# A change to a kernel

A Trainium2 kernel in raw Bass. Each change is traced through the code before it is run; then its result is given, and at the end why.

## The inputs

From the reference program:

~~~python
D_MODEL = 1024
BATCH = 1
SEQ = 256
DEPTH = 2
D_MIX = D_MODEL
GROUP_W = D_MIX // 4
HEAD_DIM = 64
GLA_HEADS = GROUP_W // HEAD_DIM
GLA_GATE_RANK = 16
GLA_GATE_NORMALIZER = 16.0
GLA_CHUNK = 64
FOX_HEADS = GROUP_W // HEAD_DIM
FOX_BLOCK = 128
SSM_HEADS = GROUP_W // HEAD_DIM
SSM_HEAD_DIM = HEAD_DIM
SSM_GROUPS = 2
SSM_STATE = 128
SSM_CONV = 4
SSM_CHUNK = 128
SSM_XBC = GROUP_W + 2 * SSM_GROUPS * SSM_STATE
SC_GROUPS = 4
SC_CONV = 3
D_FF = 2816
EPS = 1e-6
GLA_COLS = 4 * GROUP_W + GLA_GATE_RANK
FOX_COLS = 3 * GROUP_W + FOX_HEADS
SSM_COLS = GROUP_W + SSM_XBC + SSM_HEADS
SC_COLS = 3 * GROUP_W
IN_COLS = GLA_COLS + FOX_COLS + SSM_COLS + SC_COLS
NSA_HEADS = 8
NSA_KV_HEADS = 2
NSA_GROUP = NSA_HEADS // NSA_KV_HEADS
MOBA_HEADS = 8
MIX_WIDTH = (NSA_HEADS + MOBA_HEADS) * HEAD_DIM
ROT_DIM = HEAD_DIM // 4
ROPE_THETA = 500000.0
CMP_LEN = 32
CMP_STRIDE = 16
CMP_HIDDEN = 256
SLC_BLOCK = 64
SLC_TOPN = 16
WINDOW = 512
MOBA_BLOCK = 256
MOBA_TOPK = 3
def setup_inputs(seed=0):
    out = dict(first_inputs(seed))
    for name, value in second_inputs(seed + 1).items():
        if name != "x":
            out[name + "_2"] = value
    return out
def setup_inputs(seed=0):
    import zlib
    import numpy as np
    out = dict(_drawn_inputs(seed))
    spreads = {}
    factors = {'ffn1_norm': 3.231,
     'gla_b_gate': 3.86,
     'gla_norm': 8.0,
     'fox_b_forget': 2.673,
     'fox_q_norm': 6.02,
     'fox_k_norm': 7.46,
     'fox_out_norm': 4.628,
     'ssm_conv_b': 3.214,
     'ssm_norm': 4.972,
     'sc_out_norm': 5.037,
     'ffn2_norm': 5.89,
     'norm_ffn1_2': 8.0,
     'norm_mix_2': 8.0,
     'pos_ck_2': 8.0,
     'pos_cv_2': 18.985,
     'norm_ffn2_2': 8.0,
     'norm_final_2': 7.847}
    for name, (base, spread) in spreads.items():
        noise = np.random.default_rng([zlib.crc32(name.encode()), seed]).standard_normal(out[name].shape)
        drawn = base * np.exp(spread * noise) if base else spread * noise
        out[name] = jnp.asarray(drawn.astype(out[name].dtype))
    for name, factor in factors.items():
        out[name] = (out[name] * factor).astype(out[name].dtype)
    return out
~~~

## The kernel

This version passes the check below. Parts that the changes do not touch are left out, as marked.

~~~python
from contextlib import ExitStack
import numpy as np
import concourse.bass as bass
from concourse import mybir
F32 = mybir.dt.float32
F32R = mybir.dt.float32r
I32 = mybir.dt.int32
ALU = mybir.AluOpType
ACT = mybir.ActivationFunctionType
AX = mybir.AxisListType.X
P = 128
SEQ, D, FF, DEPTH = 256, 1024, 2816, 2
NT = SEQ // P
KD = D // P
# ... lines 15 to 18 left out
SLOT = 1024
RING = 6
AHEAD = 4
STEPS = FF // P
FFN_SLOTS = 3 * STEPS
CHUNKS1 = 30
WO_SLOTS = KD
# ... lines 26 to 30 left out
MIX2 = CHUNKS + WO_SLOTS
LAYER1 = 2 * FFN_SLOTS + MIX1
LAYER2 = 2 * FFN_SLOTS + MIX2
N_SLOTS = DEPTH * (LAYER1 + LAYER2)
NCMP = 15
# ... lines 36 to 41 stand in the diff
    assert c != NO_SLOT
    return c - (c > NO_SLOT)
IP_BANK1 = [6, 5, 4, 7] + [6 - m % 2 for m in range(4, CHUNKS1 // 2)]
SCORED1, TURNED1 = {21: 0, 22: 1}, {22: 0, 23: 1}
# ... lines 46 to 51 left out
GAIN_AT = {"gla": 0, "fox": 2, "ssd": 4, "sc": 6}
# ... lines 53 to 83 left out
    at, out = 0, {}
# ... lines 85 to 88 left out
CON, CON_W = columns([("ident", P), ("negq", P), ("negT", P), ("glam", P), ("greset", 2 * SEQ),
# ... lines 90 to 96 left out
    def add(self, name, bank, by_slot=None, times=1):
# ... lines 98 to 108 left out
    for T in range(NT):
        for half in range(2):
# ... lines 111 to 113 left out
    for T in range(NT):
        for half in range(2):
# ... lines 116 to 133 left out
        for name, bank in AFTER1.get(c, ()):
# ... lines 135 to 159 left out
        for at, name, bank in ((HID0_TURNED, ("hidT", 0), 7), (KC_DONE, "kc", 7), (CMP_SCORED, "cmp_st", 7), (CMP_BACK, "cmp_s", 2),
                               (CMP_TURNED, "cmp_pt", 2), (HID1_TURNED, ("hidT", 1), 1), (VC_DONE, "vc", 0),
                               (CMP_WEIGHED, ("cmp_o", 0), 2), (CMP_WEIGHED, ("cmp_o", 1), 3)):
# ... lines 163 to 171 left out
class Layer:
# ... lines 173 to 178 left out
        self.deep = l + blk * DEPTH
# ... lines 180 to 184 left out
    def bank(self, name):
        b, k, _, _ = self.turns.of[name]
        return b, self.l * self.turns.count[b] + (self.blk * DEPTH * TURNS1.count[b] + k)
    def fulls(self, name):
        b, _, k, _ = self.turns.of[name]
# ... lines 190 to 194 left out
    def splits(self, n):
        return self.split0 + n - sum(whole <= n for whole in self.whole) + 1 + RING
    def before(self, n):
        p = self.pos[n] - RING
# ... lines 199 to 205 stand in the diff
        def sem(name):
            return ctx.enter_context(nc.semaphore(name))
        raw = sb("raw", [P, RING, SLOT])
        whi = sb("whi", [P, RING, SLOT], F32R)
        wlo = sb("wlo", [P, RING, SLOT], F32R)
        x = sb("x", [P, NT, D])
        xs = sb("xs", [P, NT, D])
        turned = sb("turned", [P, KD, 2, SEQ], F32R)
        thi, tlo = turned[:, :, 0, :], turned[:, :, 1, :]
        gain = sb("gain", [P, 3 * KD])
        ones = sb("ones", [P, P])
# ... lines 217 to 220 left out
        con = sb("con", [P, CON_W])
# ... lines 222 to 226 left out
        stat = sb("stat", [P, 256])
        mix = sb("mix", [P, MIX_W])
        kept = mix[:, 0:4 * SEQ].rearrange("p (s c n) -> p s c n", s=2, c=2)
        twin = [ctx.enter_context(nc.psum_tensor(f"twin{b}", [P, 1024], F32)) for b in range(4)]
        tiles = [twin[s][:].rearrange("p (c n) -> p c n", c=2) for s in range(2)]
        bank = [twin[b // 2][:, (b % 2) * 512:(b % 2 + 1) * 512] for b in range(8)]
# ... lines 233 to 241 left out
        def carve(fields):
            part, at = {}, 0
# ... lines 244 to 250 left out
            return part
# ... lines 252 to 260 left out
            ("vsw", 512), ("mv", 1024), ("gate", 64), ("hidT", 512), ("hid", 128),
            ("hu", 128), ("hk", 64), ("hv", 128), ("hvr", 256), ("kc", 32), ("vcd", 512), ("cs", 256), ("cpT", 256),
            ("P", 2304), ("pt", 1536), ("nm", 8), ("rowsum", 8), ("fac", 8),
            ("cmx", 16), ("cfac", 16)])
        def m1(name, width):
# ... lines 266 to 272 stand in the diff
        hi_done = sem("hi_done")
        split_done = sem("split_done")
        slot_used = sem("slot_used")
        bank_full = [sem(f"bank_full{b}") for b in range(8)]
        bank_read = [sem(f"bank_read{b}") for b in range(8)]
        sq_done = sem("sq_done")
        ones_set = sem("ones_set")
        thi_done = sem("thi_done")
        lower_done, summed, rooted_done = sem("lower_done"), sem("summed"), sem("rooted_done")
        sg_done = sem("sg_done")
        hf_done = sem("hf_done")
        hhi_done = sem("hhi_done")
        act_own, dve_own = sem("act_own"), sem("dve_own")
        sm_max = sem("sm_max")
        events = {}
        def ev(name):
            if name not in events:
                events[name] = sem(name)
            return events[name]
        def wait_full(eng, L, name):
            b, _, _, by_slot = L.turns.of[name]
            if by_slot is None:
                eng.wait_ge(bank_full[b], L.fulls(name) + 1)
            else:
                eng.wait_ge(slot_used, L.slot0 + (by_slot + 1 + RING))
        def wait_drained(eng, L, name):
            b, k = L.bank(name)
            eng.wait_ge(bank_read[b], k + 2)
        def claim(pe, L, name):
            b, k = L.bank(name)
            pe.wait_ge(bank_read[b], k + 1)
            return bank[b]
        def updated(eng, L, w, T, half):
            if w == 0:
                b, k = L.bank(("R", 0) if (T, half) == (NT - 1, 1) else ("acc", 0, T, half))
                eng.wait_ge(bank_read[b], k + 1)
# ... lines 309 to 314 left out
        def early_ready(eng, L, w, j):
            if w == 1:
                eng.wait_ge(ev("early_lower"), 4 * L.deep + j + 1)
            else:
                wait_drained(eng, L, ("norm", w, j))
        def gain_of(L, w, k):
            return gain[:, w * KD + k:w * KD + k + 1]
# ... lines 322 to 326 left out
        def full(L, name, ins):
            ins.then_inc(bank_full[L.bank(name)[0]], 1)
        def drained(L, name, ins):
            ins.then_inc(bank_read[L.bank(name)[0]], 1)
# ... lines 331 to 358 left out
        layers = [Layer(l, blk) for blk in range(2) for l in range(DEPTH)]
# ... lines 360 to 362 left out
        def _(sp):
            def snap(value):
                return value if isinstance(value, int) else sp.snap(value)
            def load(L, n, i=0):
# ... lines 367 to 369 left out
                if last in L.whole:
                    free = snap(L.slot0 + (last + 1 + RING))
                    sp.wait_ge(slot_used, free)
                else:
                    free = snap(L.splits(last) + RING * i)
                    sp.wait_ge(split_done, free)
                sp.dma_start(raw[:, place, :], w_d[bass.ds(slot, 1)].rearrange("a p n -> (a p) n")).then_inc(s_raw[place], 16)
            def layer(l, blk):
                L = Layer(l, blk)
                mixer = MIX2 if blk else MIX1
                begun = L.deep == 0
# ... lines 381 to 392 stand in the diff
                row = snap(l + 0)
                done = snap(L.slot0 + RING)
                sp.wait_ge(slot_used, done)
                src, width = (par2_d, PAR2_W) if blk else (par1_d, PAR1_W)
                sp.dma_start(par[:, 0:width], src[bass.ds(row, 1)].rearrange("a p n -> (a p) n")).then_inc(s_par, 16)
                for n in range(FFN_SLOTS, FFN_SLOTS + mixer):
                    load(L, n)
                with sp.Fori(0, FFN_SLOTS // RING) as i:
                    for n in range(RING):
                        load(L, FFN_SLOTS + mixer + n, i)
                if L.deep == 2 * DEPTH - 1:
                    mixed = snap(L.slot0 + FFN_SLOTS + mixer + RING)
                    sp.wait_ge(slot_used, mixed)
                    sp.dma_start(last_gain, last_gain_d).then_inc(s_par, 16)
                row = snap(L.deep + 1)
                b, k = L.bank(("norm", 2, KD // 2 - 1))
                used = snap(k + 2)
                sp.wait_ge(bank_read[b], used)
                sp.dma_start(gain[:], gain_d[bass.ds(row, 1)].rearrange("a p n -> (a p) n")).then_inc(s_gain, 16)
# ... lines 412 to 416 left out
            sp.wait_ge(ev("first_ready"), 2)
            sp.dma_start(out_d[:, 0, :], xs[:, 0, :]).then_inc(s_out, 16)
            sp.wait_ge(ev("left_ready"), 1)
            sp.dma_start(out_d[:, NT - 1, 0:LEFT], xs[:, NT - 1, 0:LEFT]).then_inc(s_out, 16)
            sp.wait_ge(s_out, 3 * 16)
            sp.wait_ge(s_gain, 16 * (2 * DEPTH + 1))
            for place in range(RING):
                sp.wait_ge(s_raw[place], 16 * last_uses(place))
        @block.gpsimd
        def _(pool):
            def split_lo(L, n, i=0):
                place, _ = L.raw_use(n)
# ... lines 429 to 440 stand in the diff
                        split_lo(L, n, i + begun)
                for n in range(FFN_SLOTS, FFN_SLOTS + mixer):
                    if n not in L.whole:
                        split_lo(L, n)
# ... lines 445 to 447 left out
            power, v = stat[:, 16:17], stat[:, 24:24 + NT]
            pool.wait_ge(sq_done, 2 * DEPTH * 6 * NT)
            nc.gpsimd.memset(power, -0.5).then_inc(ev("power_set"), 1)
            pool.wait_ge(ev("power_set"), 1)
            for T in range(NT):
                pool.wait_ge(sq_done, 2 * DEPTH * 6 * NT + 2 * T + 2)
                nc.gpsimd.tensor_scalar(v[:, T:T + 1], stat[:, P + T:P + T + 1], stat[:, P + NT + T:P + NT + T + 1], EPS, ALU.add, ALU.add).then_inc(ev("last_mean"), 1)
                pool.wait_ge(ev("last_mean"), T + 1)
                nc.gpsimd.tensor_tensor(stat[:, T:T + 1], v[:, T:T + 1], power, ALU.pow).then_inc(ev("last_root"), 1)
        @block.tensor
        def _(pe):
            def wait_slot(L, n, i=0):
                pe.wait_ge(split_done, L.splits(n) + RING * i)
# ... lines 461 to 475 left out
            def fm_tile(L, n, out, i=0, w=0, ready=None, midway=None, wide=False):
# ... lines 477 to 480 left out
                fm_part(L, n, out, range(KD // 2, KD), w, False, True, ready, wide).then_inc(slot_used, 1)
            def head(L, w, n, first, second, wide=False):
                ready = lambda j: early_ready(pe, L, w, j)
                low, high = range(KD // 2), range(KD // 2, KD)
                wait_slot(L, n)
                fm_part(L, n, first, low, w, True, False, ready, wide)
                x_turned(L, w, 1)
                wait_slot(L, n + 1)
                fm_part(L, n + 1, second, low, w, wide, False, None, wide)
                fm_part(L, n, first, high, w, False, True, ready, wide).then_inc(slot_used, 1)
                fm_part(L, n + 1, second, high, w, False, True, None, wide).then_inc(slot_used, 1)
            def root_spread(L, w, name):
                out = claim(pe, L, name)
                pe.wait_ge(ev("root_ready"), 3 * L.deep + w + 1)
                for T in range(NT):
                    mm = pe.transpose(out[:, T * P:(T + 1) * P], stat[:, T:T + 1].to_broadcast([P, P]), ident)
                full(L, name, mm)
            def tm_half(L, n, out, T):
# ... lines 499 to 501 left out
                for k in range(KD):
# ... lines 503 to 509 left out
                    if T == NT - 1 and k % 4 == 3:
                        mm.then_inc(slot_used, 1)
# ... lines 512 to 533 left out
            def acc_slot(L, n, ahi, alo, acc, first=False, i=0, midway=None):
# ... lines 535 to 540 left out
                mm.then_inc(slot_used, 1)
            def tail(L, slots, acc, next_norm):
                last = slots[-1][0]
                for half in range(2):
                    for n, ahi, alo, inputs_ready in slots:
# ... lines 546 to 550 left out
                        if half == 1:
                            mm.then_inc(slot_used, 1)
                            if n == slots[0][0]:
                                x_turned(*next_norm, 0)
            def last_tail(L, slots, acc):
# ... lines 556 to 560 left out
                        acc_part(L, n, ahi, alo, acc, half, 0, False, n == last)
                for half in range(2):
                    for n, ahi, alo, _ in slots:
                        mm = acc_part(L, n, ahi, alo, acc, half, NT - 1, False, n == last)
# ... lines 565 to 583 stand in the diff
                accs = lambda T, half: ("acc", f, T, half)
                def gate_up(n, s, turn, i=0, midway=None, wide=True):
                    b, k = L.bank(("up", f, s))
                    pe.wait_ge(bank_read[b], k + turn + 1)
                    fm_tile(L, base + n, bank[2 * s], i, 2 * f, midway=midway, wide=wide)
                    fm_tile(L, base + n + 1, bank[2 * s + 1], i, 2 * f, wide=wide)
                def h_ready(step, i=0):
                    b, k = L.bank(("up", f, step % 2))
                    pe.wait_ge(bank_read[b], k + step // 2 + 2 + i)
                def down(n, step, i=0, first=False):
# ... lines 594 to 601 stand in the diff
                    down(7, 1, i)
                    gate_up(8, 1, i + 1, i)
                    down(10, 2, i)
                gate_up(FFN_SLOTS - 7, 0, STEPS // 2 - 1)
                gate_up(FFN_SLOTS - 5, 1, STEPS // 2 - 1, wide=False)
                slots = []
                for n, step, c in ((FFN_SLOTS - 3, STEPS - 3, SEQ), (FFN_SLOTS - 2, STEPS - 2, 0), (FFN_SLOTS - 1, STEPS - 1, 2 * SEQ)):
                    made = lambda step=step: h_ready(step)
                    slots.append((base + n, hhi[:, c:c + SEQ], hlo[:, c:c + SEQ], made))
# ... lines 611 to 614 left out
            def mask_scores(out, mask):
                ends = bass.AP(out.tensor, out.offset, [out.ap[0], (2 * P, 2), (1, P)])
                pe.matmul(ends, identR[:], mask.unsqueeze(1).to_broadcast([P, 2, P]), start=True, stop=False, skip_group_check=True)
            half_rows = lambda h: slice(HD * h, HD * h + HD)
# ... lines 619 to 637 left out
            def early_tile(L, c, n, out):
                if c in (2, 3):
                    fm_tile(L, n, out, w=1, midway=(lambda: root_spread(L, 1, ("R", "mix"))) if c == 2 else None)
                else:
                    fm_tile(L, n, out, ready=(lambda j: wait_drained(pe, L, ("norm", 1, j))) if c == 4 else None)
            def first_mixer(L):
# ... lines 644 to 653 left out
                def gate_logits():
                    out = claim(pe, L, "gla_z")
                    pe.wait_ge(s_par, 16 * L.deep + 16)
# ... lines 657 to 699 left out
                def state_outputs():
# ... lines 701 to 707 left out
                    for t in range(2):
                        c = t * SEQ
                        for e in range(2):
                            h = 2 * t + e
                            pe.matmul(out[half_rows(e), c:c + SEQ], xd[:, h * HD:(h + 1) * HD], Mt[:, h * 384:h * 384 + SEQ], start=(t == 0), stop=False,
                                      skip_group_check=True)
# ... lines 714 to 870 left out
            def second_mixer(L):
# ... lines 872 to 894 left out
                def compress(c, s, n, out):
# ... lines 896 to 899 left out
                    for k in range(4):
                        step = 4 * s + k
                        at, wide = (c * NCT + step) * 2 * NCMP, 32 if step < NCT - 1 else 2 * NCMP
# ... lines 903 to 930 left out
                def weighted(p):
# ... lines 932 to 936 left out
                    turned = lambda h: m2("pt", 1536)[:, (p % 2 * 2 + h) * 384:(p % 2 * 2 + h + 1) * 384]
# ... lines 938 to 954 left out
                def compressed_scores():
# ... lines 956 to 959 left out
                    for r in range(4):
                        mm = pe.matmul(out[32 * r:32 * r + 32, 0:SEQ], m2("kc", 32), qraw[:, r * SEQ:(r + 1) * SEQ], start=True, stop=True,
                                       skip_group_check=True)
# ... lines 963 to 995 left out
                for c in range(2, MIX2):
# ... lines 997 to 1006 left out
                    else:
                        n = c - CHUNKS
                        k = (n + 4) % KD
                        if n < 4:
                            wait_drained(pe, L, sums_of(8 + n))
                            acc_slot(L, FFN_SLOTS + c, early[1][:, n, 0, :], early[1][:, n, 1, :], wo, n == 0,
                                     midway=(lambda: hidden_turned(1)) if c == HID1_TURNED else None)
                        elif n < KD - 2:
                            if n == 4:
                                wait_drained(pe, L, ("cmp_o", 0))
                            acc_slot(L, FFN_SLOTS + c, thi[:, k, :], tlo[:, k, :], wo)
                        elif n == KD - 2:
                            made = lambda: wait_drained(pe, L, ("cmp_o", 1))
                            tail(L, [(FFN_SLOTS + c + t, thi[:, k + t, :], tlo[:, k + t, :], made) for t in range(2)], wo, (L, 2))
                    if c == HID0_TURNED:
                        hidden_turned(0)
                    if c == KC_DONE:
                        pe.wait_ge(s_par, 16 * L.deep + 16)
# ... lines 1025 to 1028 left out
                        scores_back()
                    if c == CMP_TURNED:
                        compressed_turned()
                    if c == VC_DONE:
                        compressed_values()
# ... lines 1034 to 1042 stand in the diff
                ffn(L, 1, (behind[at], 0) if at in behind else None)
        @block.scalar
        def _(act):
            def split_hi(L, n, i=0):
                place, uses = L.raw_use(n)
                act.wait_ge(s_raw[place], 16 * uses + 16 * i + 16)
                act.wait_ge(slot_used, L.slot0 + (L.before(n) + 1 + RING) + RING * i)
                cols = split_columns(L, n)
                nc.scalar.copy(whi[:, place, cols], raw[:, place, cols]).then_inc(hi_done, 1)
            def squares(L, w, half):
                for T in range(NT):
                    updated(act, L, w, T, half)
                    h = slice(half * 512, half * 512 + 512)
                    c = P + NT * half + T
                    nc.scalar.activation(xs[:, T, h], x[:, T, h], ACT.Square, scale=D ** -0.5,
                                     accum_out=stat[:, c:c + 1]).then_inc(sq_done, 1)
            def upper_x(L, w, half):
                for j in (2 * half, 2 * half + 1):
                    wait_full(act, L, ("norm", w, j))
                    for c in range(2):
                        k = 2 * j + c
                        nc.scalar.activation(turned_x(w, k)[:, 0, :], psum(L, ("norm", w, j))[:, c * SEQ:(c + 1) * SEQ], ACT.Copy,
                                             scale=gain_of(L, w, k)).then_inc(thi_done, 1)
# ... lines 1066 to 1068 left out
            def norm(L, w, soon):
                if w == 0:
                    act.wait_ge(s_gain, 16 * L.deep + 16)
                upper_x(L, w, 0)
                for n in soon[0:1]:
                    split_hi(L, n)
                squares(L, w, 0)
                for n in soon[1:2]:
                    split_hi(L, n)
                upper_x(L, w, 1)
                squares(L, w, 1)
# ... lines 1080 to 1087 stand in the diff
                    act.wait_ge(ev("rescaled"), 4 * L.deep + j + 1)
                    nc.scalar.copy(thi[:, 2 * j:2 * j + 2, :], psum(L, ("norm", 1, j))[:].rearrange("p (k n) -> p k n", k=2)).then_inc(ev("upper_again"), 1)
                    if j != 2:
                        split_hi(L, FFN_SLOTS + AHEAD + 1 + min(j, 2))
            def ffn(L, f, last=False):
                base = f * (FFN_SLOTS + (MIX2 if L.blk else MIX1))
                steps0 = (2 * L.deep + f) * STEPS
                def lower_kept(s, j, up, i=0):
                    act.wait_ge(slot_used, L.slot0 + (base + up + 1 + RING) + RING * i)
                    nc.scalar.copy(kept[:, s], tiles[s][:, :, SEQ:2 * SEQ]).then_inc(lower_done, 1)
                def step(s, j, between, behind, i=0, at=None):
# ... lines 1099 to 1101 left out
                    for n in between:
                        split_hi(L, base + n, i)
# ... lines 1104 to 1121 left out
            def first_mixer(L, own):
# ... lines 1123 to 1131 left out
                def with_squares(name, copy, square, done, source, scale=1.0):
                    wait_full(act, L, name)
                    nc.scalar.activation(square, source, ACT.Square).then_inc(done, 1)
                    drained(L, name, nc.scalar.activation(copy, source, ACT.Copy, scale=scale))
# ... lines 1136 to 1146 left out
                def upper(b, i, dst):
                    act.wait_ge(ev(f"{b}_scaled"), L.one)
                    nc.scalar.copy(dst, psum(L, f"{b}_r")[:].rearrange("p (t n) -> p t n", t=2)).then_inc(thi_done, 1)
                act.wait_ge(s_par, 16 * L.deep + 16)
                normalised(L)
                for c in range(STAGES1):
# ... lines 1153 to 1210 left out
                    if c == 30:
                        wait_drained(act, L, ("ip", DB))
                        nc.scalar.activation(m1("sq", 1024)[:, 512:1024], m1("dy", 512), ACT.Square).then_inc(ev("sc_squares"), 1)
# ... lines 1214 to 1217 left out
            def second_mixer(L, own):
# ... lines 1219 to 1222 left out
                def taken(m):
# ... lines 1224 to 1235 left out
                    elif m in (GATES, VSW):
                        T = int(m == VSW)
                        nc.scalar.activation(m2("gate", 64)[:, T * 32:T * 32 + 24], out[:, GW:GATED], ACT.Exp, scale=-1.0).then_inc(ev("gates_exp"), 1)
# ... lines 1239 to 1241 left out
                def pair_exps(p):
                    act.wait_ge(sm_max, DEPTH * 2 + L.l * PAIRS + (p + 1))
                    for h in range(2):
                        S = psum(L, ("s", p, h))
                        pr = probs_of(p, h)
                        for T, cols in ((0, slice(0, P)), (1, slice(P, 3 * P))):
                            f = p % 2 * 4 + T * 2 + h
                            ins = nc.scalar.activation(pr[:, cols], S[:, cols], ACT.Exp, bias=m2("nm", 8)[:, f:f + 1],
                                                       accum_out=m2("rowsum", 8)[:, f:f + 1])
# ... lines 1251 to 1259 left out
                def sums_kept(p):
# ... lines 1261 to 1264 left out
                    else:
                        nc.scalar.copy(early[1][:, p - 8, 0, :], source).then_inc(thi_done, 1)
                def upper(at, source):
                    nc.scalar.copy(thi[:, at:at + 2, :], source.rearrange("p (k n) -> p k n", k=2)).then_inc(ev("y_upper"), 1)
                def hidden_exp(c):
                    act.wait_ge(ev(f"gelu_in{c}"), L.one)
                    part = lambda ap: ap.rearrange("p (t n) -> p t n", n=32)[:, :, 0:2 * NCMP]
                    nc.scalar.activation(part(psum(L, ("hidT", c))[:, 128:192]), part(m2("hu", 128)[:, c * 64:c * 64 + 64]), ACT.Exp,
                                         scale=-2.0 * 0.044715 * (2.0 / np.pi) ** 0.5).then_inc(ev(f"gelu_e{c}"), 1)
                for c in range(MIX2):
# ... lines 1275 to 1288 left out
                    if c - 1 == CMP_BACK:
                        act.wait_ge(ev("cmp_max"), L.one)
                        scores = psum(L, "cmp_s")[:, 0:256]
                        nc.scalar.activation(scores, scores, ACT.Exp, scale=SCALE).then_inc(ev("cmp_exp"), 1)
                    if c - 1 == HID1_TURNED:
                        hidden_exp(1)
                    ahead = AHEAD + (LAST[M3] <= c <= CMP_SCORED)
                    if c >= AHEAD and c != CMP_SCORED and c + ahead < MIX2 + AHEAD and FFN_SLOTS + c + ahead not in L.whole:
                        split_hi(L, FFN_SLOTS + c + ahead)
# ... lines 1298 to 1304 left out
                        wait_full(act, L, "cmp_pt")
                        drained(L, "cmp_pt", nc.scalar.copy(m2("cpT", 256), psum(L, "cmp_pt")[:, 0:256]))
                    if c - 1 == CMP_WEIGHED:
                        for j in range(2):
                            act.wait_ge(ev("y_summed"), L.l * 2 + (j + 1))
# ... lines 1310 to 1323 stand in the diff
                nc.scalar.preload_act_table_set("silu_and_others")
                norm(L, 2, ())
                ffn(L, 1, at not in behind)
            end = layers[-1]
            for T in range(NT):
                for half in range(2):
                    wait_drained(act, end, ("acc", 1, T, half))
                    h, c = slice(half * 512, half * 512 + 512), P + NT * half + T
                    nc.scalar.activation(mix[:, 4096 + 512 * (2 * T + half):4608 + 512 * (2 * T + half)], x[:, T, h], ACT.Square, scale=D ** -0.5, accum_out=stat[:, c:c + 1]).then_inc(sq_done, 1)
                    if (T, half) == (NT - 1, 0):
                        act.wait_ge(ev("last_root"), 1)
                        act.wait_ge(ev("gained"), 2)
                        nc.scalar.activation(xs[:, 0, 512:D], xs[:, 0, 512:D], ACT.Copy, scale=stat[:, 0:1]).then_inc(ev("first_ready"), 1)
            act.wait_ge(ev("last_root"), NT)
            act.wait_ge(ev("gained"), 2 * NT)
            nc.scalar.activation(xs[:, NT - 1, LEFT:D], xs[:, NT - 1, LEFT:D], ACT.Copy, scale=stat[:, NT - 1:NT]).then_inc(ev("right_ready"), 1)
            act.wait_ge(ev("right_ready"), 1)
            nc.scalar.dma_start(out_d[:, NT - 1, LEFT:D], xs[:, NT - 1, LEFT:D]).then_inc(s_out, 16)
        @block.vector
        def _(dve):
# ... lines 1344 to 1362 left out
            def roots(own, squares_done, ready):
                dve.wait_ge(sq_done, squares_done)
                zero, v, t, vh = (bank[7][:, 2 * i:2 * i + NT] for i in range(4))
                y = stat[:, 0:NT]
                own.link(dve.memset(zero, 0.0))
                for T in range(NT):
                    own.step(dve.scalar_tensor_tensor(v[:, T:T + 1], zero[:, 0:1], stat[:, P + T:P + T + 1], stat[:, P + NT + T:P + NT + T + 1],
                                                      ALU.add, ALU.add))
                own.wait()
                own.link(dve.tensor_scalar(v, v, EPS, None, ALU.add))
                own.step(dve.tensor_scalar(vh, v, -0.5, None, ALU.mult))
                own.link(dve.tensor_scalar(t.bitcast(I32), v.bitcast(I32), 1, None, ALU.logical_shift_right))
                own.link(dve.tensor_scalar(y.bitcast(I32), t.bitcast(I32), -1.0, float(0x5f3759df), ALU.mult, ALU.add))
                for step in range(3):
                    own.link(dve.tensor_tensor(t, vh, y, ALU.mult))
                    own.link(dve.tensor_tensor(t, t, y, ALU.mult))
                    if step < 2:
                        own.link(dve.scalar_tensor_tensor(y, t, 1.5, y, ALU.add, ALU.mult))
                dve.scalar_tensor_tensor(y, t, 1.5, y, ALU.add, ALU.mult).then_inc(ready, 1)
            def lower_x(L, w, half):
                for j in (2 * half, 2 * half + 1):
                    dve.wait_ge(thi_done, 28 * L.deep + ((0, 8, 20)[w] + 2 * j + 2))
                    for c in range(2):
                        k = 2 * j + c
                        xhi, xlo = (turned_x(w, k)[:, i, :] for i in range(2))
                        ins = dve.scalar_tensor_tensor(xlo, psum(L, ("norm", w, j))[:, c * SEQ:(c + 1) * SEQ], gain_of(L, w, k),
                                                       xhi.bitcast(F32), ALU.mult, ALU.subtract)
                    if w == 1:
                        ins.then_inc(ev("early_lower"), 1)
                    else:
                        drained(L, ("norm", w, j), ins)
            def add_to_x(L, name, factor, half, tiles=range(NT)):
                for T in tiles:
                    wait_full(dve, L, name(T, half))
                    part = x[:, T, half * 512:(half + 1) * 512]
                    drained(L, name(T, half), dve.scalar_tensor_tensor(part, psum(L, name(T, half))[:], factor, part, ALU.mult, ALU.add))
            def norm(L, own, w, added=None):
                for half in range(2):
                    if added is not None:
# ... lines 1402 to 1407 stand in the diff
                    out = psum(L, ("norm", 1, j))
                    for c in range(2):
                        part = out[:, c * SEQ:(c + 1) * SEQ]
                        ins = dve.scalar_tensor_tensor(part, part, gain_of(L, 1, 2 * j + c), root[:], ALU.mult, ALU.mult)
                    ins.then_inc(ev("rescaled"), 1)
                def lower(j):
                    dve.wait_ge(ev("upper_again"), 4 * L.deep + j + 1)
                    drained(L, ("norm", 1, j), dve.tensor_tensor(tlo[:, 2 * j:2 * j + 2, :], psum(L, ("norm", 1, j))[:].rearrange("p (k n) -> p k n", k=2),
                                                                 thi[:, 2 * j:2 * j + 2, :].bitcast(F32), ALU.subtract))
                scaled(0)
                for j in range(1, KD // 2):
                    scaled(j)
                    lower(j - 1)
                lower(KD // 2 - 1)
# ... lines 1422 to 1424 left out
            def ffn(L, f):
                base = f * (FFN_SLOTS + (MIX2 if L.blk else MIX1))
                steps0 = (2 * L.deep + f) * STEPS
                def step(s, j, up, i=0, at=None, wide=True):
                    c = s * SEQ if at is None else at
                    both, gate, h = tiles[s][:, :, 0:SEQ], kept[:, s, 0, :], tiles[s][:, 1, 0:SEQ]
                    if wide:
                        dve.wait_ge(lower_done, (2 * L.deep + f) * (STEPS - 1) + (j + 1) + 2 * i)
                        dve.tensor_tensor(both, both, kept[:, s], ALU.add).then_inc(summed, 1)
                        dve.wait_ge(summed, (2 * L.deep + f) * (STEPS - 1) + (j + 1) + 2 * i)
                    else:
                        dve.wait_ge(slot_used, L.slot0 + (base + up + 1 + RING) + RING * i)
                    if j == 0:
                        wait_drained(dve, L, ("R", f))
# ... lines 1439 to 1442 left out
                    dve.tensor_tensor(hlo[:, c:c + SEQ], h, hhi[:, c:c + SEQ].bitcast(F32), ALU.subtract).then_inc(bank_read[2 * s + 1], 1)
# ... lines 1444 to 1452 left out
            def set_masks():
                dve.wait_ge(s_rest, 16)
# ... lines 1455 to 1473 left out
            def first_mixer(L, own):
# ... lines 1475 to 1478 left out
                dve.wait_ge(s_par, 16 * L.deep + 16)
# ... lines 1480 to 1548 left out
                def decayed(h):
                    g, part = h // 2, slice(h * 384, (h + 1) * 384)
# ... lines 1551 to 1556 left out
                def normal(name, i):
                    wait_full(dve, L, name)
                    gain_of_head = p1(("fqg", "fkg")[i])
                    part = slice(i * 512, (i + 1) * 512)
# ... lines 1561 to 1590 left out
                def scaled(b):
                    wait_full(dve, L, f"{b}_r")
                    out = psum(L, f"{b}_r")
                    for t in range(2):
                        part, g = slice(t * SEQ, (t + 1) * SEQ), GAIN_AT[b] + t
# ... lines 1596 to 1714 left out
            def second_mixer(L, own):
# ... lines 1716 to 1790 left out
                part = lambda ap: ap.rearrange("p (t n) -> p t n", n=32)[:, :, 0:2 * NCMP]
                mine = lambda name, c: part(m2(name, 128)[:, c * 64:(c + 1) * 64])
                def gelu(c):
                    wait_full(dve, L, ("hidT", c))
                    out = psum(L, ("hidT", c))
                    turned, t1, t2 = (part(out[:, i * 64:(i + 1) * 64]) for i in range(3))
# ... lines 1797 to 1804 left out
                    if c == 0:
                        drained(L, ("hidT", 0), dve.tensor_tensor(part(m2("hk", 64)), turned, hv, ALU.mult))
# ... lines 1807 to 1813 left out
                def moba_remainders(p):
                    dve.wait_ge(thi_done, 28 * L.deep + (16 + p - 7))
                    hi, lo = (early[1][:, p - 8, i, :] for i in range(2))
                    drained(L, sums_of(p), dve.tensor_tensor(lo, psum(L, sums_of(p))[:, 0:SEQ], hi.bitcast(F32), ALU.subtract))
# ... lines 1818 to 1821 left out
                for c in range(MIX2):
# ... lines 1823 to 1836 left out
                    if c - 1 == CMP_BACK:
# ... lines 1838 to 1840 left out
                        dve.tensor_tensor(s3, s3, bc(cmx.unsqueeze(2), [P, 16, 16]), ALU.subtract).then_inc(ev("cmp_max"), 1)
# ... lines 1842 to 1882 left out
                        for j in range(2):
                            out = psum(L, ("cmp_o", j))
                            drained(L, ("cmp_o", j), remainders_of_y(j, 2 * j, out[:]))
            dve.memset(ones[:], 1.0).then_inc(ones_set, 1)
# ... lines 1887 to 1897 stand in the diff
                (first_mixer, second_mixer)[L.blk](L, own)
                norm(L, own, 2, (L, lambda T, half: ("wo", T, half), 1.0))
                ffn(L, 1)
                if at in behind:
                    norm(behind[at], own, 0, (L, lambda T, half: ("acc", 1, T, half), 0.5))
            end = layers[-1]
            dve.wait_ge(s_par, 16 * 2 * DEPTH + 16)
            acc = lambda T, half: ("acc", 1, T, half)
            for T in range(NT):
                for half in range(2):
                    add_to_x(end, acc, 0.5, half, (T,))
                    cols = slice(half * 512, half * 512 + 512)
                    wait_drained(dve, end, acc(T, half))
                    dve.tensor_tensor(xs[:, T, cols], x[:, T, cols], last_gain[:, cols], ALU.mult).then_inc(ev("gained"), 1)
                    if (T, half) == (NT - 1, 0):
                        dve.wait_ge(ev("gained"), 1)
                        dve.wait_ge(ev("last_root"), 1)
                        dve.tensor_scalar(xs[:, 0, 0:512], xs[:, 0, 0:512], stat[:, 0:1], None, ALU.mult).then_inc(ev("first_ready"), 1)
            dve.wait_ge(ev("gained"), 2 * NT)
            dve.wait_ge(ev("last_root"), NT)
            dve.tensor_scalar(xs[:, NT - 1, 0:LEFT], xs[:, NT - 1, 0:LEFT], stat[:, NT - 1:NT], None, ALU.mult).then_inc(ev("left_ready"), 1)
def constants():
    con = np.zeros((P, CON_W), np.float32)
# ... lines 1921 to 1931 left out
    for at, picks in ((1, ((0, 0, 1), (1, -1, 0))), (3, ((2, 0, 1), (3, -1, 0))), (5, ((2, 1, 0), (3, 0, 1))), (7, ((0, 1, 0), (1, 0, 1)))):
# ... lines 1933 to 1937 left out
    n, T = np.arange(16)[None, None, None, :], np.arange(NT)[None, :, None, None]
# ... lines 1939 to 1967 left out
    for at, col in columns:
        out[:, at:at + col.shape[1]] = col
    return out
def first_mixer_slots(w_in, w_out):
    names = ["a_q", "a_k", "a_v", "a_g", "a_lr", "b_q", "b_k", "b_v", "b_f", "c_z", "c_xbc", "c_dt", "d_b", "d_c", "d_v"]
    widths = [GW] * 4 + [16] + [GW] * 3 + [H] + [GW, 3 * GW, H] + [GW] * 3
    part = dict(zip(names, np.split(w_in, np.cumsum(widths)[:-1], axis=1)))
# ... lines 1975 to 1986 left out
def second_mixer_slots(w_in, w_ck1, w_cv1, w_out):
# ... lines 1988 to 1993 left out
    turned = [[fm(moba[:, c + t * P:c + (t + 1) * P]) for c in (0, 512)] for t in range(4)]
# ... lines 1995 to 2019 left out
def first_parameters(a, l):
# ... lines 2021 to 2038 left out
    put("ygain", np.concatenate([a[n][l] for n in ("gla_norm", "fox_out_norm", "ssm_norm", "sc_out_norm")]).reshape(KD, P).T)
    return par
def second_parameters(a, l):
    par = np.zeros((P, PAR2_W), np.float32)
    for name, source in (("posk", "pos_ck_2"), ("posv", "pos_cv_2")):
        par[:, PAR2[name][0]:PAR2[name][1]] = a[source][l].reshape(NCT, 2, HD).transpose(1, 2, 0).reshape(P, NCT)
    ck2, cv2 = rows_tiles(a["w_ck2_2"][l]), rows_tiles(a["w_cv2_2"][l])
    par[:, PAR2["ck2"][0]:PAR2["ck2"][1]] = np.concatenate([ck2, ck2], axis=2).reshape(P, 4 * HD)
    par[:, PAR2["cv2"][0]:PAR2["cv2"][1]] = cv2.reshape(P, 2 * HD)
    return par
def kernel(**inputs):
    import concourse.bacc as bacc
    from concourse.bass_utils import run_bass_kernel_spmd
    a = {name: np.asarray(value) for name, value in inputs.items()}
    gains = [a[n][l] for l in range(DEPTH) for n in ("ffn1_norm", "mix_norm", "ffn2_norm")]
# ... lines 2054 to 2059 stand in the diff
        "last_gain": np.ascontiguousarray(replicated(a["norm_final_2"])),
        "par1": np.stack([first_parameters(a, l) for l in range(DEPTH)]),
        "par2": np.stack([second_parameters(a, l) for l in range(DEPTH)]),
        "con": constants(),
# ... lines 2064 to 2066 left out
    out_d = nc.dram_tensor("out_0_dram", (P, NT, D), F32, kind="ExternalOutput").ap()
    build(nc, *args, out_d)
    result = run_bass_kernel_spmd(nc, [{f"in_{n}_dram": v for n, v in arrays.items()}], core_ids=[0])
    return np.asarray(result.results[0]["out_0_dram"]).transpose(1, 0, 2).reshape(1, SEQ, D)
~~~

## The check

Each version is built for the chip and then run in the instruction-level simulator with its race detector on. The run must end, and the outputs must be finite and agree with the reference within bounds. A version can fail by a data race, a semaphore race, a deadlock, NaN or inf, wrong values, a read of memory that it has not written, or a refusal by the build. The simulator fills memory that was never written with NaN and refuses most reads of bytes that still belong to an earlier tile.

## Change 1, to the kernel above

~~~diff
--- before.py
+++ after.py
@@ -36,6 +36,7 @@
 NCT = 16
 MIX_W = 16600
 SPARE = 8192
+WARM = 10
 LEFT = 640
 XBC1, XBC2, XBC0, ROWS, ZG, GG, FQ, FK, GQ, GK, FV, GV, DC, DV, DB = range(CHUNKS1 // 2)
 def slot1(c):
@@ -199,7 +200,7 @@
         while p >= 0 and p not in self.pos:
             p -= RING
         return self.pos.index(p) if p >= 0 else p
-def build(nc, x_d, w_d, gain_d, last_gain_d, par1_d, par2_d, con_d, out_d):
+def build(nc, x_d, xt_d, w_d, gain_d, last_gain_d, par1_d, par2_d, con_d, out_d):
     with ExitStack() as ctx:
         def sb(name, shape, dt=F32):
             return ctx.enter_context(nc.sbuf_tensor(name, shape, dt))
@@ -266,7 +267,9 @@
             return mix[:, M1_[name]:M1_[name] + width]
         def m2(name, width):
             return mix[:, M2_[name]:M2_[name] + width]
-        s_x = [sem(f"x_loaded{part}") for part in range(3)]
+        xt = mix[:, SPARE:SPARE + KD * SEQ].rearrange("p (k n) -> p k n", k=KD)
+        s_x = [sem(f"x_loaded{T}") for T in range(NT)]
+        s_xt = [sem(f"xt_loaded{part}") for part in range(3)]
         s_rest = sem("rest_of_con_loaded")
         s_con, s_par, s_gain, s_out = sem("con_loaded"), sem("par_loaded"), sem("gain_loaded"), sem("out_stored")
         s_raw = [sem(f"raw_loaded{i}") for i in range(RING)]
@@ -381,12 +384,11 @@
                 if begun:
                     for n in range(RING):
                         load(L, n)
-                        if n < 2:
-                            for j in range(2 - n):
-                                cols = slice(n * 512 + j * 256, 512 + n * 512 if n else 256 + j * 256)
-                                sp.dma_start(x[:, :, cols], x_d[:, :, cols]).then_inc(s_x[n + 2 * j], 16)
-                        if n == 0:
-                            sp.wait_ge(s_raw[0], 16)
+                        if n == 1:
+                            sp.dma_start(xt[:, 4:8], xt_d[:, 4:8]).then_inc(s_xt[2], 16)
+                        if n == 2:
+                            for T in range(NT):
+                                sp.dma_start(x[:, T, :], x_d[:, T, :]).then_inc(s_x[T], 16)
                 with sp.Fori(0, FFN_SLOTS // RING - begun) as i:
                     for n in range(RING):
                         load(L, n, i + begun)
@@ -429,12 +431,27 @@
                 pool.wait_ge(hi_done, L.splits(n) - RING + RING * i)
                 cols = split_columns(L, n)
                 nc.gpsimd.tensor_tensor(wlo[:, place, cols], raw[:, place, cols], whi[:, place, cols].bitcast(F32), ALU.subtract).then_inc(split_done, 1)
-            pool.wait_ge(split_done, 1 + RING)
+            def lower_half(n, half):
+                cols = slice(half * 512, half * 512 + 512)
+                return nc.gpsimd.tensor_tensor(wlo[:, n, cols], raw[:, n, cols], whi[:, n, cols].bitcast(F32), ALU.subtract)
+            pool.wait_ge(split_done, RING)
+            pool.wait_ge(s_raw[0], 16)
+            nc.gpsimd.tensor_copy(whi[:, 0, 512:SLOT], raw[:, 0, 512:SLOT]).then_inc(ev("early_hi_right"), 1)
+            for n in range(3):
+                if n == 0:
+                    pool.wait_ge(ev("early_hi_right"), 1)
+                else:
+                    pool.wait_ge(hi_done, n + 1)
+                pool.wait_ge(ev("early_rest"), n + 1)
+                lower_half(n, 1).then_inc(split_done, 1)
+            pool.wait_ge(hi_done, 4)
+            lower_half(3, 0).then_inc(ev("fourth_rest"), 1)
+            lower_half(3, 1).then_inc(split_done, 1)
             for L in layers:
                 mixer = MIX2 if L.blk else MIX1
                 begun = L.deep == 0
                 if begun:
-                    for n in range(1, RING):
+                    for n in range(4, RING):
                         split_lo(L, n)
                 with pool.Fori(0, FFN_SLOTS // RING - begun) as i:
                     for n in range(RING):
@@ -565,19 +582,47 @@
                         if half == 1:
                             mm.then_inc(slot_used, 1)
             def x_turned(L, w, half):
-                if L.deep + w == 0:
-                    pe.wait_ge(s_x[half], 16)
                 for T in range(NT):
                     updated(pe, L, w, T, half)
                 outs = [claim(pe, L, ("norm", w, j)) for j in (2 * half, 2 * half + 1)]
                 for j, out in zip((2 * half, 2 * half + 1), outs):
-                    if L.deep + w == 0 and j == 1:
-                        pe.wait_ge(s_x[2], 16)
                     for c in range(2):
                         for T in range(NT):
                             k = 2 * j + c
                             mm = pe.transpose(out[:, c * SEQ + T * P:c * SEQ + (T + 1) * P], x[:, T, k * P:(k + 1) * P], ident)
                     full(L, ("norm", w, j), mm)
+            def first_half_tile(L, n, half):
+                out, first = bank[n], half * (KD // 2)
+                if n == 0:
+                    pe.wait_ge(ev(("early_hi", "early_hi_right")[half]), 1)
+                else:
+                    pe.wait_ge(hi_done, n + 1)
+                for k in range(first, first + KD // 2):
+                    if n == 0:
+                        pe.wait_ge(ev("first_lower"), k + 1)
+                    pe.matmul(out, whi[:, n, k * P:(k + 1) * P], turned[:, k].rearrange("p c n -> p (c n)"), start=k == 0, stop=False, skip_group_check=True)
+                if half:
+                    pe.wait_ge(split_done, n + 1 + RING)
+                elif n < 3:
+                    pe.wait_ge(ev("early_rest"), n + 1)
+                else:
+                    pe.wait_ge(ev("fourth_rest"), 1)
+                for k in range(first, first + KD // 2):
+                    mm = pe.matmul(out[:, 0:SEQ], wlo[:, n, k * P:(k + 1) * P], thi[:, k, :], start=False, stop=k == KD - 1, skip_group_check=True)
+                if half:
+                    mm.then_inc(slot_used, 1)
+            def first_steps(L):
+                for j in range(KD // 2):
+                    pe.sem_inc(bank_full[j], 1)
+                for half in range(2):
+                    for n in range(2):
+                        first_half_tile(L, n, half)
+                for half in range(2):
+                    first_half_tile(L, 2, half)
+                pe.wait_ge(s_con, 16)
+                root_spread(L, 0, ("R", 0))
+                for half in range(2):
+                    first_half_tile(L, 3, half)
             def ffn(L, f, next_norm):
                 base = f * (FFN_SLOTS + (MIX2 if L.blk else MIX1))
                 steps0 = (2 * L.deep + f) * STEPS
@@ -594,8 +639,11 @@
                     h_ready(step, i)
                     c = (step % 2) * SEQ
                     acc_slot(L, base + n, hhi[:, c:c + SEQ], hlo[:, c:c + SEQ], accs, first, i)
-                head(L, 2 * f, base, bank[0], bank[1], wide=True)
-                gate_up(2, 1, 0, midway=lambda: root_spread(L, 2 * f, ("R", f)))
+                if L.deep + f == 0:
+                    first_steps(L)
+                else:
+                    head(L, 2 * f, base, bank[0], bank[1], wide=True)
+                    gate_up(2, 1, 0, midway=lambda: root_spread(L, 2 * f, ("R", f)))
                 down(4, 0, first=True)
                 with pe.Fori(0, STEPS // 2 - 2) as i:
                     gate_up(5, 0, i + 1, i)
@@ -1034,9 +1082,9 @@
                     if c == CMP_WEIGHED:
                         compressed_weighted()
             pe.sem_inc(slot_used, RING)
-            pe.wait_ge(s_con, 16)
             pe.wait_ge(ones_set, 1)
-            x_turned(layers[0], 0, 0)
+            for _ in range(WARM):
+                pe.matmul(bank[6][:, 0:P], ones[:], ones[:], start=True, stop=True)
             for at, L in enumerate(layers):
                 ffn(L, 0, (L, 1))
                 (first_mixer, second_mixer)[L.blk](L)
@@ -1080,8 +1128,22 @@
                 for n in soon[2:]:
                     split_hi(L, n)
                 split_hi(L, ffn_slot(L, w))
-                if L.deep + w == 0:
-                    nc.scalar.dma_start(con[:, P:CON_W], con_d[:, P:CON_W]).then_inc(s_rest, 16)
+            def first_norm(L):
+                act.sem_inc(hi_done, 1)
+                act.wait_ge(s_gain, 16)
+                for half in range(2):
+                    for k in range(4 * half, 4 * half + 4):
+                        if k % 2 == 0:
+                            act.wait_ge(s_xt[min(k // 2, 2)], 16)
+                        nc.scalar.activation(thi[:, k, :], xt[:, k, :], ACT.Copy, scale=gain_of(L, 0, k)).then_inc(thi_done, 1)
+                    split_hi(L, 1 + half)
+                act.wait_ge(s_x[0], 16)
+                for half in range(2):
+                    h, c = slice(half * 512, half * 512 + 512), P + NT * half
+                    nc.scalar.activation(xs[:, 0, h], x[:, 0, h], ACT.Square, scale=D ** -0.5, accum_out=stat[:, c:c + 1]).then_inc(sq_done, 1)
+                split_hi(L, 3)
+                split_hi(L, AHEAD)
+                nc.scalar.dma_start(con[:, P:CON_W], con_d[:, P:CON_W]).then_inc(s_rest, 16)
             def normalised(L):
                 root_kept(L, ("R", "mix"))
                 for j in range(KD // 2):
@@ -1310,14 +1372,18 @@
                             if j == 0:
                                 act.wait_ge(slot_used, L.slot0 + (FFN_SLOTS + LAST[MV1] + 1 + RING))
                             upper(2 * j, psum(L, ("cmp_o", j))[:])
+            nc.scalar.dma_start(gain[:], gain_d[0]).then_inc(s_gain, 16)
+            for part in range(2):
+                nc.scalar.dma_start(xt[:, 2 * part:2 * part + 2], xt_d[:, 2 * part:2 * part + 2]).then_inc(s_xt[part], 16)
+            nc.scalar.preload_act_table_set("silu_and_others")
             nc.scalar.dma_start(ident, con_d[:, 0:P]).then_inc(s_con, 16)
-            nc.scalar.dma_start(gain[:], gain_d[0]).then_inc(s_gain, 16)
-            nc.scalar.preload_act_table_set("silu_and_others")
-            split_hi(layers[0], 0)
             own = Own(act, act_own)
             for at, L in enumerate(layers):
                 mixer = MIX2 if L.blk else MIX1
-                norm(L, 0, (1, 2, 3) if at == 0 else (AHEAD - 1,))
+                if at == 0:
+                    first_norm(L)
+                else:
+                    norm(L, 0, (AHEAD - 1,))
                 ffn(L, 0)
                 norm(L, 1, (FFN_SLOTS + AHEAD - 1,))
                 (first_mixer, second_mixer)[L.blk](L, own)
@@ -1402,6 +1468,30 @@
                         add_to_x(*added, half)
                     lower_x(L, w, half)
                 roots(own, L.deep * (6 * NT) + (w + 1) * 2 * NT, ev("root_ready"))
+            def first_norm(L, own):
+                def lower_first(n):
+                    dve.tensor_tensor(wlo[:, n, 0:512], raw[:, n, 0:512], whi[:, n, 0:512].bitcast(F32), ALU.subtract).then_inc(ev("early_rest"), 1)
+                dve.wait_ge(s_raw[0], 16)
+                dve.tensor_copy(whi[:, 0, 0:512], raw[:, 0, 0:512]).then_inc(ev("early_hi"), 1)
+                for k in range(KD):
+                    dve.wait_ge(thi_done, k + 1)
+                    ins = dve.scalar_tensor_tensor(tlo[:, k, :], xt[:, k, :], gain_of(L, 0, k), thi[:, k, :].bitcast(F32), ALU.mult, ALU.subtract)
+                    ins.then_inc(ev("first_lower"), 1)
+                    if k % 2:
+                        dve.wait_ge(ev("first_lower"), k + 1)
+                        dve.sem_inc(bank_read[k // 2], 1)
+                    if k == 3:
+                        dve.wait_ge(ev("early_hi"), 1)
+                        lower_first(0)
+                        dve.wait_ge(hi_done, 2)
+                        lower_first(1)
+                dve.wait_ge(hi_done, 3)
+                lower_first(2)
+                dve.wait_ge(s_x[1], 16)
+                for half in range(2):
+                    h, c = slice(half * 512, half * 512 + 512), P + NT * half + 1
+                    dve.scalar_tensor_tensor(xs[:, 1, h], x[:, 1, h], 1.0 / D, x[:, 1, h], ALU.mult, ALU.mult, accum_out=stat[:, c:c + 1]).then_inc(sq_done, 1)
+                roots(own, 2 * NT, ev("root_ready"))
             def normalised(L):
                 wait_drained(dve, L, ("R", "mix"))
                 def scaled(j):
@@ -1887,11 +1977,8 @@
             for b in range(8):
                 dve.sem_inc(bank_read[b], 1)
             dve.sem_inc(split_done, RING)
-            dve.wait_ge(hi_done, 1)
-            dve.tensor_tensor(wlo[:, 0, :], raw[:, 0, :], whi[:, 0, :].bitcast(F32), ALU.subtract).then_inc(split_done, 1)
-            dve.wait_ge(s_con, 16)
             own = Own(dve, dve_own)
-            norm(layers[0], own, 0)
+            first_norm(layers[0], own)
             for at, L in enumerate(layers):
                 ffn(L, 0)
                 norm(L, own, 1, (L, lambda T, half: ("acc", 0, T, half), 0.5))
@@ -2054,6 +2141,7 @@
     gains += [a[n][l] for l in range(DEPTH) for n in ("norm_ffn1_2", "norm_mix_2", "norm_ffn2_2")]
     arrays = {
         "x": np.ascontiguousarray(a["x"][0].reshape(NT, P, D).transpose(1, 0, 2)),
+        "xt": np.ascontiguousarray(a["x"][0].T.reshape(KD, P, SEQ).transpose(1, 0, 2)),
         "w": stream(a),
         "gain": np.concatenate([np.stack(gains).reshape(2 * DEPTH, 3 * KD, P).transpose(0, 2, 1),
                                 np.zeros((1, P, 3 * KD), np.float32)]),
~~~

### Trace

1. Hunks in order.
- `WARM = 10`, and `build` gains `xt_d`.
- `xt` is laid over `mix`; `s_x` shrinks to two, and `s_xt` has three.
- SP loads `xt[:, 4:8]` after slot 1 and `x` by T after slot 2.
- Pool copies the right half of `whi[:, 0]` and makes the right half of `wlo` for slots 0 to 2 and both halves for slot 3.
- PE loses the first transposes and gains `first_half_tile`, `first_steps` and ten warm matmuls into bank 6.
- ACT gets `first_norm` and reordered DMAs.
- DVE gets `first_norm`.
- The host adds `"xt"` second in `arrays`.

2. Shapes. `SPARE` = 8192 and KD*SEQ = 2048, so `xt` ends at column 10240 of 16600. `kept` is columns 0 to 1023. The host's `.T.reshape(8,128,256).transpose(1,0,2)` gives [P, k, token], matching `thi[:, k, :]`. The argument list follows `arrays`: x, xt, w, gain, matching `build`. The generation of `args` is left out. Other early users of those `mix` columns, if any, are also left out; the mixers run after `ffn(L, 0)`.

3. Who loads `xt`? ACT loads k 0-1 on `s_xt[0]` and k 2-3 on `s_xt[1]`; SP loads 4-7 on `s_xt[2]`. ACT waits at k = 0, 2, 4, 6 on indices 0, 1, 2, 2, each with its own semaphore and full 16. DVE reads `xt` and `gain` after `thi_done >= k + 1`, so it inherits both the `s_xt` and `s_gain` waits.

4. `hi_done` counts. ACT `sem_inc` gives 1, `split_hi` of slots 1, 2, 3, 4 gives 2, 3, 4, 5. Pool's `split_lo(4)` wants splits(4)-RING = 5, the usual count. Slot 0 is whole only by `early_hi` (DVE, columns 0:512) and `early_hi_right` (Pool, 512:1024). Does any reader trust the false count of 1? PE for n = 0 waits on the two events instead. Pool waits on `early_hi_right`, and DVE on `early_hi` before `lower_first(0)`. No reader of slot 0 relies on the 1.

5. `split_done`. DVE seeds 6; Pool's slots 0 to 3 bring 7, 8, 9, 10. For n < 3 Pool first waits `early_rest >= n + 1`, so 7+n also covers DVE's left half. SP's refill of `raw[:, 0]` (slot 6) waits 7. By then DVE's copy is done (it waited on `early_hi` before `lower_first(0)`) and Pool's copy is done (`early_hi_right`). For slot 3, Pool's two halves are ordered for PE separately: `fourth_rest` for the left and 10 for the right. The left one is a Pool instruction just before the right; could SP refill `raw[:, 3]` while it still reads? Core k of Pool handles the same partitions of both in turn, and an instruction's completion follows all cores finishing their shares, so 10 implies the left is done.

6. Reuse of `whi` and `wlo`. `split_hi(6)` waits `slot_used >= 7`. PE's first increment is in tile 0 half 1, after it waited 7 on `split_done`, hence after DVE's and Pool's reads of `whi[:, 0]`. Slots 1, 2, 3 repeat this with 8, 9, 10. `slot_used` rises in slot order: (0,1), (1,1), (2,1), (3,1).

7. PE order. Tiles (0,0), (1,0), (0,1), (1,1), (2,0), (2,1), root spread, (3,0), (3,1). `turned[:, k]` is guarded by `first_lower >= k+1` in tile 0; half 0 covers k 0-3, half 1 covers 4-7. Tile 1 runs after the same half, and tiles 2 and 3 after all eight. Columns k*128 of half 0 are 0:512, exactly the left split.

8. PSUM flags. Each of banks 0 to 3 has `start` only at k = 0 and is one group of its own, so the interleaving of banks 0 and 1 does not clear bits. The `wlo` product adds into columns 0:256, all set by the first wide matmul at k = 0. The wide columns 256:512 hold whi times tlo, which the summing step adds. That is the full three-term product.

9. Bank counts. The removed transposes gave one `bank_full` and one `bank_read` per norm tile. `first_steps` increments `bank_full[0..3]`; DVE increments `bank_read[k // 2]` at k = 1, 3, 5, 7. Is `("norm", 0, j)` in bank j? The table lines are left out. `head` waits `("norm", w, j)` drained before writing banks 0 and 1, while accumulators occupy others, which is consistent with bank j. The skipped `gate_up(2, 1, 0)` wait protected banks 2 and 3, which nobody has used yet.

10. Deadlock walk. DVE at k = 3 waits `hi_done >= 2`: ACT `split_hi(1)` follows its k 0-3 and needs `slot_used >= 2`, already 6. Then DVE does k 4-7, waits 3 (ACT `split_hi(2)`), then `s_x[1]`, then `sq_done >= 4`. ACT's squares need only `s_x[0]`. Root needs nothing from PE. PE's tile 3 waits `hi_done >= 4` and Pool. SP's loads 0-5 need only seeded counts. No cycle.

11. `sq_done` now has two incrementers, ACT 2 and DVE 2. The wait is for the full 4, and a fifth needs a post-FFN `x`, which needs this root. Hence no substitution. `stat` columns are 128, 130 from ACT and 129, 131 from DVE, matching `roots`. DVE's (x/D)*x equals the square with scale D^-0.5 on ACT. Whether `accum_out` on `scalar_tensor_tensor` sums is something the Trainium skill does not say for that instruction; this stays a small risk.

12. Removed waits. PE's `s_x` waits go. Its next read of `x` follows DVE's `add_to_x`, and DVE is ordered after `s_x[1]` itself and `s_x[0]` through `sq_done`. DVE's `s_con` wait goes; PE takes it before `root_spread`, and DVE waits for the drained `("R", 0)`, so later uses are ordered. ACT's squares of `xs[:, 0]` and DVE's of `xs[:, 1]` are disjoint.

13. Warm matmuls read `ones` after `ones_set` and write bank 6. Roots use bank 7. The Trainium skill's PSUM page makes a collision a matter of the same bank and quadrant, so these two do not meet. Later PE writes to bank 6 follow in order with their own start. Operands: Pool's copy is SBUF to SBUF with no PSUM, and it already writes F32R into `wlo`.

14. Weighing. No fault was found. The riskiest new access is the shared making of slot 0, closed by `pool.wait_ge(ev("early_rest"), n + 1)` ahead of the `split_done` increment. Remaining doubts are the unseen bank table, hidden users of `mix`, and the DVE accumulator form. The version is expected to pass.

Verdict before the run: it passes the check (chance of passing: 82 in 100).

### Result

The version passed the check. It also gave the right result on a Trainium2 chip.

## Why change 1 passed

A near version failed with a semaphore race:

~~~text
SemaphoreRace: Activation (I-8951) increments semaphore 116:hi_done from 1 to 2 and is not ordered after Pool (I-909)'s wait for it >= 1, which can be met by Pool (I-907) (incremented it to 1) and also by this update: on hardware the wait may pass after either.
~~~

From that version to this one:

~~~diff
--- before.py
+++ after.py
@@ -437,7 +437,10 @@
             pool.wait_ge(split_done, RING)
             pool.wait_ge(s_raw[0], 16)
-            nc.gpsimd.tensor_copy(whi[:, 0, 512:SLOT], raw[:, 0, 512:SLOT]).then_inc(hi_done, 1)
+            nc.gpsimd.tensor_copy(whi[:, 0, 512:SLOT], raw[:, 0, 512:SLOT]).then_inc(ev("early_hi_right"), 1)
             for n in range(3):
-                pool.wait_ge(hi_done, n + 1)
+                if n == 0:
+                    pool.wait_ge(ev("early_hi_right"), 1)
+                else:
+                    pool.wait_ge(hi_done, n + 1)
                 pool.wait_ge(ev("early_rest"), n + 1)
                 lower_half(n, 1).then_inc(split_done, 1)
@@ -591,6 +594,6 @@
             def first_half_tile(L, n, half):
                 out, first = bank[n], half * (KD // 2)
-                if (n, half) == (0, 0):
-                    pe.wait_ge(ev("early_hi"), 1)
+                if n == 0:
+                    pe.wait_ge(ev(("early_hi", "early_hi_right")[half]), 1)
                 else:
                     pe.wait_ge(hi_done, n + 1)
@@ -1127,4 +1130,5 @@
                 split_hi(L, ffn_slot(L, w))
             def first_norm(L):
+                act.sem_inc(hi_done, 1)
                 act.wait_ge(s_gain, 16)
                 for half in range(2):
~~~

The fragile place is slot 0 of `whi`: DVE copies columns 0:512 and Pool copies 512:1024, while ACT makes slots 1 onward and counts them on `hi_done`.

In the near version Pool's copy incremented `hi_done` and Pool then waited for it to reach 1. The message names Pool's increment (I-907), Pool's wait (I-909) and ACT's increment (I-8951), which takes `hi_done` from 1 to 2. ACT's increment was ordered neither after that wait nor after Pool's increment, so either could meet it. The rule is that an increment which a wait did not count, but which could also meet it, must be ordered after the wait or after the increments that the wait counted.

Here the copy signals `ev("early_hi_right")`, which only that copy increments, and Pool waits on that event for n = 0. PE's wait for the right half moved too, to `ev(("early_hi", "early_hi_right")[half])`. In the near version it was `pe.wait_ge(hi_done, n + 1)`, so a count supplied by ACT could likely have let PE read an unfinished copy (not run).

`act.sem_inc(hi_done, 1)` keeps the numbering: ACT supplies the seed 1, then 2 to 5 for slots 1 to 4. Every printed `hi_done` wait in the new opening is for 2 or more, so it needs the matching ACT copy.

The trace in hindsight. The forecast was right. Step 4 decided it: it recounts `hi_done` as 1, then 2 to 5, and shows slot 0's readers using the two events. It asks whether a reader trusts the false count, but never tests which engines could meet one wait, which is the near version's fault. Step 14 names the shared making of slot 0 as the riskiest new access, but takes the `early_rest` wait as what closes it, not the new event.

Step 9 is false in "The removed transposes gave one `bank_full` and one `bank_read`": they gave `bank_full` only, and `bank_read` came from `drained` in `lower_x`. Its placement of norm tile j in bank j, and its accumulator banks, rest on left-out lines. Step 2's view of other `mix` users does too.

The passing result settles for this run the doubts over banks, `mix` and the DVE `accum_out`; the separate chip run gave the right result.

To carry over. When part of a counted series of copies moves to another engine, list for each wait on that counter every increment that could meet it; where one is ordered neither after the wait nor after the increments it counts, give the moved part its own semaphore and let the original engine supply the missing count.
